# A change to a kernel

A Trainium2 kernel in Tile for eight cores. Each change is traced through the code before it is run; then its result is given, and at the end why.

## The inputs

From the reference program:

~~~python
D_MODEL = 1024
BATCH = 1
SEQ = 1024
DEPTH = 1
ATT_HEADS = 8
ATT_HEAD_DIM = D_MODEL // ATT_HEADS // 2
ATT_V_DIM = 2 * ATT_HEAD_DIM
ATT_WIDTH = ATT_HEADS * ATT_V_DIM
Q_BLOCK = 128
SSM_WIDTH = D_MODEL // 2
SSM_GROUP = 16
SSM_GROUPS = SSM_WIDTH // SSM_GROUP
SSM_STATE = 64
DT_MIN = 1e-3
DT_MAX = 1e-1
N_BRANCHES = 2
SPLIT_SIZES = [ATT_WIDTH] * 4 + [SSM_WIDTH] * 2 + [D_MODEL] * N_BRANCHES
IN_WIDTH = sum(SPLIT_SIZES)
EPS = 1e-5
kernel_name = 'hybrid_diffattn_s5_gated_block'
_first_inputs = setup_float32
_narrow_inputs = setup_float32
~~~

The reference program's inputs, by name, type and shape, before any split over the cores:

~~~text
x: bfloat16 [1, 1024, 1024]
norm_g: bfloat16 [1, 1024]
w_in: bfloat16 [1, 1024, 7168]
lambda_q1: bfloat16 [1, 64]
lambda_k1: bfloat16 [1, 64]
lambda_q2: bfloat16 [1, 64]
lambda_k2: bfloat16 [1, 64]
subln_g: bfloat16 [1, 128]
w_o_att: bfloat16 [1, 1024, 1024]
ssm_lambda_re: bfloat16 [1, 32, 64]
ssm_lambda_im: bfloat16 [1, 32, 64]
ssm_log_dt: bfloat16 [1, 32]
ssm_b_re: bfloat16 [1, 32, 64, 16]
ssm_b_im: bfloat16 [1, 32, 64, 16]
ssm_c_re: bfloat16 [1, 32, 16, 64]
ssm_c_im: bfloat16 [1, 32, 16, 64]
ssm_d: bfloat16 [1, 32, 16]
w_glu: bfloat16 [1, 512, 512]
b_glu: bfloat16 [1, 512]
w_o_ssm: bfloat16 [1, 512, 1024]
w_out: bfloat16 [1, 1024, 1024]
final_g: bfloat16 [1024]
~~~

## The kernel

This version passes the check below. Lines that stand in the diff are not repeated here, as marked.

~~~python
import functools
import math
import numpy as np
import concourse.bass as bass
from concourse import mybir
from concourse.kernels.custom_comms.operand import DstId, remote_transfer
from concourse.libnrt import PhysicalAddress, get_dma_mask_from_physical, logical_to_physical_core_id
BF = mybir.dt.bfloat16
F32 = mybir.dt.float32
HF = mybir.dt.float16
I32 = mybir.dt.int32
OP = mybir.AluOpType
AF = mybir.ActivationFunctionType
AX = mybir.AxisListType
CORES = [list(range(8))]
P = 128
EPS = 1e-5
RG = ("core_a", "core_b", "hbm")
MAGIC = 12582912.0
def input_shard_spec():
    g4 = (None, RG, None)
    return {
        "ssm_lambda_re": g4,
        "ssm_lambda_im": g4,
        "ssm_log_dt": (None, RG),
        "ssm_b_re": (None, RG, None, None),
        "ssm_b_im": (None, RG, None, None),
        "ssm_c_re": (None, RG, None, None),
        "ssm_c_im": (None, RG, None, None),
        "ssm_d": (None, RG, None),
    }
@functools.cache
def routes(lg, node):
    first = lg - lg % 8
    cores = [logical_to_physical_core_id(first + r, node, trn_type="TRN2") for r in range(8)]
    me = cores[lg % 8]
    allowed = [get_dma_mask_from_physical(me, d) for d in cores]
    taken, pair = 0, [0] * 8
    for r in sorted(range(8), key=lambda r: bin(allowed[r]).count("1")):
        free = [e for e in range(16) if (allowed[r] & ~taken) >> e & 1][:2]
        pair[r] = sum(1 << e for e in free)
        taken |= pair[r]
    ids = []
    for d in cores:
        pa = PhysicalAddress.from_phys(d)
        ids.append(DstId(rid=pa.rid, pnc=pa.pnc))
    return lg % 8, ids, pair, allowed
def scatter(tc, cc, sem, parts):
    for arm in tc.SwitchCoreId([mybir.EngineType.Pool]):
        rank, ids, pair, _ = routes(arm.logical, arm.node_id_4)
        tr = []
        for r in range(8):
            src, dst = parts(rank, r)
            tr.append(remote_transfer(dst_ids=[ids[r]], dma_engine_mask=pair[r], remote_sem=sem.sem, src=src, dst=dst))
        cc.remote_dma_fused(tr)
def kernel(tc, ins, outs):
    nc = tc.nc
    out = outs[0]
    V, S, G, T = nc.vector, nc.scalar, nc.gpsimd, nc.tensor
    D = nc.sync
    pid = nc.partition_id()
    slopes = nc.inline_tensor(
        np.array([[2.0 ** -(h + 1)] for h in range(8)], dtype=np.float32), name="alibi_slopes"
    )
    u_dr = nc.dram_tensor("u_chunks", [P, 512], BF)
    y_dr = nc.dram_tensor("y_rows", [1024, 64], BF)
    from contextlib import ExitStack
    with ExitStack() as es:
        cp = es.enter_context(tc.tile_pool(name="const", bufs=1))
        wk = es.enter_context(tc.tile_pool(name="work", bufs=2))
        wk3 = es.enter_context(tc.tile_pool(name="work3", bufs=3))
        sp = es.enter_context(tc.tile_pool(name="ssm", bufs=1))
        pb = es.enter_context(tc.tile_pool(name="psb", bufs=2, space=bass.MemoryType.PSUM))
        ps = es.enter_context(tc.tile_pool(name="pss", bufs=4, space=bass.MemoryType.PSUM))
        st = lambda nm, shp, dt=F32, tag=None: sp.tile(shp, dt, name=nm, tag=tag or nm)
        x2 = ins["x"][0]
        xt = cp.tile([P, 8, 1024], BF, name="xt", tag="xa")
        x3 = x2.rearrange("(i p) d -> p i d", p=P)
        w_in = ins["w_in"][0].rearrange("(t p) n -> p t n", p=P)
        wqk = cp.tile([P, 8, 256], BF, name="wqk")
        wvz = cp.tile([P, 8, 256], BF, name="wvz")
        wuz = cp.tile([P, 8, 128], BF, name="wuz")
        wg = cp.tile([P, 8, 256], BF, name="wg")
        off128 = pid * 128
        off64 = pid * 64
        def load_w(dst, base, n=128):
            D.dma_start(out=dst, in_=w_in[:, :, bass.ds((off128 if n == 128 else off64) + base, n)])
        lre = cp.tile([P, 2], BF, name="lre")
# ... lines 89 to 100 stand in the diff
        load_w(wqk[:, :, 128:256], 1024)
        for i in range(4, 8):
            D.dma_start(out=xt[:, i, :], in_=x3[:, i, :])
        load_w(wuz[:, :, 0:64], 4096, 64)
        load_w(wuz[:, :, 64:128], 4608, 64)
        load_w(wvz[:, :, 0:128], 2048)
        load_w(wvz[:, :, 128:256], 3072)
        slope = cp.tile([P, 1], F32, name="slope")
        D.dma_start(out=slope[:], in_=slopes[bass.ds(pid, 1), :].squeeze(0).partition_broadcast(P))
        bre = cp.tile([P, 2, 16], BF, name="bre")
        bim = cp.tile([P, 2, 16], BF, name="bim")
        cnat = cp.tile([64, 2, 2, 64], BF, name="cnat")
        dcol = cp.tile([16, 4], BF, name="dcol")
        D.dma_start(out=bre[:], in_=ins["ssm_b_re"][0].rearrange("(q g) p h -> (g p) q h", g=2))
# ... lines 115 to 121 stand in the diff
        lamv = cp.tile([P, 4, 64], BF, name="lamv")
        for k, nm in enumerate(("lambda_q1", "lambda_k1", "lambda_q2", "lambda_k2")):
            D.dma_start(out=lamv[:, k, :], in_=ins[nm][0].partition_broadcast(P))
        load_w(wg[:, :, 0:128], 5120)
        load_w(wg[:, :, 128:256], 6144)
        bgl = cp.tile([P, 4], BF, name="bgl")
        D.dma_start(out=bgl[:], in_=ins["b_glu"][0].rearrange("(t p) -> p t", p=P), allow_slow_non_contiguous=True)
        w_o = cp.tile([P, 8, 1024], BF, name="w_o")
        w_glu = cp.tile([P, 4, 512], BF, name="w_glu")
        w_os = cp.tile([P, 4, 1024], BF, name="w_os")
        w_out = cp.tile([P, 8, 1024], BF, name="w_out")
        xres = cp.tile([P, 1024], BF, name="xres")
        fgb = cp.tile([P, 1024], BF, name="fgb")
        def load_late():
            D.dma_start(out=w_glu[:], in_=ins["w_glu"][0].rearrange("(t p) n -> p t n", p=P))
            D.dma_start(out=w_os[:], in_=ins["w_o_ssm"][0].rearrange("(t p) n -> p t n", p=P))
            D.dma_start(out=w_o[:], in_=ins["w_o_att"][0].rearrange("(t p) n -> p t n", p=P))
# ... lines 139 to 144 stand in the diff
        G.affine_select(out=idf[:], in_=idf[:], compare_op=OP.is_equal, fill=0.0, base=0, pattern=[[-1, P]], channel_multiplier=1)
        idh = cp.tile([P, P], HF, name="idh")
        V.tensor_copy(idh[:], idf[:])
        V.tensor_copy(idb[:], idf[:])
        nhalf = cp.tile([P, 8], F32, name="nhalf")
        V.memset(nhalf[:], -0.5)
        m01 = cp.tile([P, 2], F32, name="m01")
        V.memset(m01[:], 0.0)
        V.memset(m01[0:64, 0:1], 0.125)
        V.memset(m01[64:128, 1:2], 0.125)
        ebase = cp.tile([P, 9], F32, name="ebase")
        V.memset(ebase[:], math.e)
        S.activation(nhalf[:, 4:5], nhalf[:, 0:1], AF.Sin)
        xT = cp.tile([P, 8, 1024], HF, name="xT")
        ms = cp.tile([P, 8], F32, name="ms")
        rstd = cp.tile([P, 8], F32, name="rstd")
        gTf = cp.tile([P, 8], F32, name="gTf")
        def scale_w(w):
            wh = w[:].bitcast(HF)
            for t in range(8):
                V.tensor_scalar(wh[:, t, :], w[:, t, :], gTf[:, t:t + 1], None, OP.mult)
            return wh
        def norm_tile(i):
            junk = wk3.tile([P, 1024], BF, name="junk", tag="scr")
            S.activation(junk[:], xt[:, i, :], AF.Square, scale=1.0 / 32.0, accum_out=ms[:, i:i + 1])
            G.tensor_scalar(ms[:, i:i + 1], ms[:, i:i + 1], EPS, None, OP.add)
            G.tensor_tensor(rstd[:, i:i + 1], ms[:, i:i + 1], nhalf[:, 0:1], OP.pow)
            xn = wk.tile([P, 1024], HF, name="xn")
            V.tensor_scalar(xn[:], xt[:, i, :], rstd[:, i:i + 1], None, OP.mult)
            tp = ps.tile([P, 8, P], HF, name="tp", tag="ps")
# ... lines 175 to 180 stand in the diff
        V.tensor_copy(gTf[:], gps[:])
# ... lines 182 to 187 stand in the diff
        zsT = cp.tile([P, 1024], BF, name="zsT")
        def proj_qk(h):
            hs = slice(h * 512, h * 512 + 512)
            pq = ps.tile([P, 512], F32, name="pq", tag="ps")
            for t in range(8):
                T.matmul(pq[:], lhsT=wqk_h[:, t, 0:128], rhs=xT[:, t, hs], start=t == 0, stop=t == 7)
            S.activation(qz[:, 0, hs], pq[:], AF.Copy, scale=m01[:, 0:1])
            V.tensor_scalar(qz[:, 1, hs], pq[:], m01[:, 1:2], None, OP.mult)
            pk = ps.tile([P, 512], F32, name="pk", tag="ps")
            for t in range(8):
                T.matmul(pk[:], lhsT=wqk_h[:, t, 128:256], rhs=xT[:, t, hs], start=t == 0, stop=t == 7)
            S.copy(kT[:, hs], pk[:])
        def proj_uz(h):
            hs = slice(h * 512, h * 512 + 512)
            pu = ps.tile([P, 512], F32, name="pu", tag="ps")
            for t in range(8):
                T.matmul(pu[:], lhsT=wuz_h[:, t, :], rhs=xT[:, t, hs], start=t == 0, stop=t == 7)
            V.tensor_copy(us[:, :, 64 * h:64 * h + 64], pu[0:64, :].rearrange("p (c j) -> p j c", j=8))
            zt = wk3.tile([P, 512], F32, name="zt", tag="scr")
            S.activation(zt[64:128, :], pu[64:128, :], AF.Tanh, scale=0.5)
            V.scalar_tensor_tensor(zsT[64:128, hs], zt[64:128, :], 1.0, pu[64:128, :], OP.add, OP.mult)
        proj_qk(0)
# ... lines 210 to 262 stand in the diff
            V.tensor_tensor_reduce(ljunk[:], lamv[:, 2 * k, :], lamv[:, 2 * k + 1, :], 1.0, 0.0, OP.mult, OP.add, lsum[:, k:k + 1])
        lexp = cp.tile([P, 2], F32, name="lexp")
        S.activation(lexp[:], lsum[:], AF.Exp)
        lam_init = 0.8 - 0.6 * math.exp(-0.3 * 0)
        nlam = cp.tile([P, 1], F32, name="nlam")
        V.tensor_tensor(nlam[:], lexp[:, 1:2], lexp[:, 0:1], OP.subtract)
        V.tensor_scalar(nlam[:], nlam[:], -lam_init, None, OP.add)
        subl = cp.tile([P, 128], F32, name="subl")
# ... lines 271 to 277 stand in the diff
            V.tensor_copy(v_sb[:, i, :], pv[:, 0:128])
            th = wk.tile([P, 128], F32, name="th")
            S.activation(th[:], pv[:, 128:256], AF.Tanh, scale=0.5)
# ... lines 281 to 286 stand in the diff
        G.tensor_tensor(t2[:], i3, i3, OP.mult)
        G.tensor_tensor(den[:], t1[:], t2[:], OP.add)
        V.reciprocal(den[:], den[:])
        G.tensor_scalar(nre[:], lr[:, :, 1:2], -1.0, None, OP.add)
        lb = li[:, :, 1:2]
        G.tensor_tensor(t1[:], nre[:], l3, OP.mult)
        G.tensor_tensor(t2[:], lb, i3, OP.mult)
        G.tensor_tensor(t1[:], t1[:], t2[:], OP.add)
        G.tensor_tensor(cr[:], t1[:], den[:], OP.mult)
        G.tensor_tensor(t1[:], lb, l3, OP.mult)
        G.tensor_tensor(t2[:], nre[:], i3, OP.mult)
        G.tensor_tensor(t1[:], t1[:], t2[:], OP.subtract)
        G.tensor_tensor(ci[:], t1[:], den[:], OP.mult)
        bbr, bbi, u1, u2 = (st(n, [P, 2, 16]) for n in ("bbr", "bbi", "u1", "u2"))
        crb, cib = cr[:].to_broadcast([P, 2, 16]), ci[:].to_broadcast([P, 2, 16])
        G.tensor_tensor(u1[:], bre[:], crb, OP.mult)
        G.tensor_tensor(u2[:], bim[:], cib, OP.mult)
        G.tensor_tensor(bbr[:], u1[:], u2[:], OP.subtract)
        G.tensor_tensor(u1[:], bim[:], crb, OP.mult)
        G.tensor_tensor(u2[:], bre[:], cib, OP.mult)
        G.tensor_tensor(bbi[:], u1[:], u2[:], OP.add)
        msk = st("msk", [P, 2, 2])
        G.memset(msk[:], 0.0)
        for g2 in range(2):
            G.memset(msk[64 * g2:64 * g2 + 64, g2, 0:1], 1.0)
            G.memset(msk[64 * g2:64 * g2 + 64, g2, 1:2], -1.0)
        bb = st("bb", [P, 4, 2, 16], BF)
# ... lines 314 to 319 stand in the diff
            T.transpose(pc[:], cnat[:, ri, :, :], idb[0:64, 0:64])
            pc4 = pc[:].rearrange("p (q g h) -> p q g h", q=2, g=2)
            for g2 in range(2):
# ... lines 323 to 354 stand in the diff
                T.transpose(pw[:, q * 2 + ri, :], win[:, q, ri].rearrange("p j h -> p (j h)"), idb[:])
        V.tensor_copy(winT[:].rearrange("p q r m -> p (q r) m"), pw[:])
        pk2 = ps.tile([16, 4, P], F32, name="pk2", tag="ps")
        for g in range(4):
            for ri in range(2):
                T.matmul(pk2[:, g, :], lhsT=bb[:, g, ri, :], rhs=hwt[:, g, ri, 0:8, :].rearrange("p n h -> p (n h)"), start=ri == 0, stop=ri == 1)
        gk = st("gk", [16, 4, P], BF)
        V.tensor_copy(gk[:], pk2[:])
        dd = st("dd", [16, 4, 16])
        G.tensor_tensor(dd[:], idf[0:16, 0:16].unsqueeze(1).to_broadcast([16, 4, 16]), dcol[:].unsqueeze(2).to_broadcast([16, 4, 16]), OP.mult)
        V.tensor_tensor(gk[:, :, 0:16], pk2[:, :, 0:16], dd[:], OP.add)
        toep = st("toep", [P, 4, P], BF)
        G.memset(toep[:], 0.0)
        for j in range(8):
            nc.sync.dma_start(out=toep[16 * j:16 * j + 16, :, 16 * j:P], in_=gk[:, :, 0:P - 16 * j])
        px = ps.tile([P, 2, 2, P], F32, name="px", tag="ps")
        for g in range(4):
            q, g2 = divmod(g, 2)
            for ri in range(2):
# ... lines 374 to 380 stand in the diff
        G.tensor_tensor(a2[:], xs[:, 1], sn, OP.mult)
        V.tensor_tensor(zr[:], a1[:], a2[:], OP.add)
        b1, b2 = st("b1", [P, 2, P]), st("b2", [P, 2, P])
        V.tensor_tensor(b1[:], xs[:, 1], cs, OP.mult)
        G.tensor_tensor(b2[:], xs[:, 0], sn, OP.mult)
        V.tensor_tensor(zi[:], b1[:], b2[:], OP.subtract)
        yr, yi = st("yr", [P, 2, P]), st("yi", [P, 2, P])
        for q in range(2):
            rho = ex[:, q, 8:9].to_broadcast([P, P])
            V.tensor_tensor_scan(yr[:, q, :], rho, zr[:, q, :], 0.0, OP.mult, OP.add)
            V.tensor_tensor_scan(yi[:, q, :], rho, zi[:, q, :], 0.0, OP.mult, OP.add)
        ssr = st("ssr", [P, 2, P], BF)
        ssi = st("ssi", [P, 2, P], BF)
        V.memset(ssr[:, :, 0:1], 0.0)
        V.memset(ssi[:, :, 0:1], 0.0)
        M = P - 1
        V.tensor_tensor(a1[:], yr[:], cs, OP.mult)
        G.tensor_tensor(a2[:], yi[:], sn, OP.mult)
        V.tensor_tensor(ssr[:, :, 1:P], a1[:, :, 0:M], a2[:, :, 0:M], OP.subtract)
        V.tensor_tensor(b1[:], yi[:], cs, OP.mult)
        G.tensor_tensor(b2[:], yr[:], sn, OP.mult)
        V.tensor_tensor(ssi[:, :, 1:P], b1[:, :, 0:M], b2[:, :, 0:M], OP.add)
        py = ps.tile([P, 4, P], F32, name="py", tag="ps")
        for g in range(4):
            q = g // 2
            T.matmul(py[:, g, :], lhsT=ut[:, g, :], rhs=toep[:, g, :], start=True, stop=False)
            for ri, sst in enumerate((ssr, ssi)):
                T.matmul(py[:, g, :], lhsT=sst[:, q, :], rhs=hwt[:, g, ri, 1:9, :].rearrange("p n h -> p (n h)"), start=False, stop=ri == 1)
        yv, y2, y3, ygl = st("yv", [P, 512]), st("y2", [P, 512]), st("y3", [P, 512]), st("ygl", [P, 8, 4, 16], BF)
        pyf = py[:].rearrange("p g m -> p (g m)")
        V.tensor_copy(yv[:], pyf)
        V.tensor_tensor(y2[:], yv[:], yv[:], OP.mult)
        V.tensor_scalar(y2[:], y2[:], 0.044715, 1.0, OP.mult, OP.add)
        V.tensor_tensor(y3[:], y2[:], yv[:], OP.mult)
        S.activation(y2[:], y3[:], AF.Tanh, scale=math.sqrt(2.0 / math.pi))
        V.tensor_scalar(y2[:], y2[:], 0.5, 0.5, OP.mult, OP.add)
        V.tensor_tensor(
            ygl[:].rearrange("p i g h -> p g i h"),
            y2[:].rearrange("p (g i h) -> p g i h", g=4, i=8),
# ... lines 420 to 496 stand in the diff
            T.transpose(pyt[:, t, :], yf[:, t * P:(t + 1) * P], idb[:])
        yT = st("yT", [P, 4, P], BF, tag="a1")
        V.tensor_copy(yT[:], pyt[:])
        hb = st("hb", [P, 4])
        G.tensor_scalar(hb[:], bgl[:], 0.5, None, OP.mult)
        pgl = ps.tile([P, 4, P], F32, name="pgl", tag="ps")
        gth = st("gth", [P, 4, P], tag="y2")
        for n in range(4):
            for t in range(4):
                T.matmul(pgl[:, n, :], lhsT=w_glu[:, t, n * P:(n + 1) * P], rhs=yT[:, t, :], start=t == 0, stop=t == 3)
            S.activation(gth[:, n, :], pgl[:, n, :], AF.Tanh, scale=0.5, bias=hb[:, n:n + 1])
        G.tensor_scalar(gth[:], gth[:], 0.25, 0.25, OP.mult, OP.add)
        yz = st("yz", [P, 4, P], tag="y3")
        G.tensor_tensor(yz[:], yT[:], zs_r[:], OP.mult)
        ysT = st("ysT", [P, 4, P], BF, tag="b1")
        V.tensor_tensor(ysT[:], gth[:], yz[:], OP.mult)
        mss = st("mss", [P, 8, P], tag="angr")
        for h in range(2):
            pm = ps.tile([P, 4, P], F32, name="pm", tag="ps")
            for n in range(4):
                for t in range(4):
                    T.matmul(pm[:, n, :], lhsT=w_os[:, t, (4 * h + n) * P:(4 * h + n + 1) * P], rhs=ysT[:, t, :], start=t == 0, stop=t == 3)
            V.scalar_tensor_tensor(mss[:, 4 * h:4 * h + 4, :], sg_r[:, 4 * h:4 * h + 4, 1, :], 1.0, pm[:], OP.add, OP.mult)
        mT = cp.tile([P, 8, P], BF, name="mT")
        for h in range(2):
            pa = ps.tile([P, 4, P], F32, name="pa", tag="ps")
            for n in range(4):
                for t in range(8):
                    T.matmul(pa[:, n, :], lhsT=w_o[:, t, (4 * h + n) * P:(4 * h + n + 1) * P], rhs=att_r[:, t, :], start=t == 0, stop=t == 7)
            ma = wk3.tile([P, 4, P], F32, name="ma", tag="scr")
            V.scalar_tensor_tensor(ma[:], sg_r[:, 4 * h:4 * h + 4, 0, :], 1.0, pa[:], OP.add, OP.mult)
            V.tensor_tensor(mT[:, 4 * h:4 * h + 4, :], ma[:], mss[:, 4 * h:4 * h + 4, :], OP.add)
        xo = wk.tile([P, 1024], F32, name="xo", tag="s_sb")
        fss = cp.tile([P, 2], F32, name="fss")
        po2 = pb.tile([P, 1024], F32, name="po2", tag="pb")
        for h in range(2):
            hs = slice(512 * h, 512 * h + 512)
            for t in range(8):
                T.matmul(po2[:, hs], lhsT=mT[:, t, :], rhs=w_out[:, t, hs], start=t == 0, stop=t == 7)
            V.scalar_tensor_tensor(xo[:, hs], po2[:, hs], 0.5, xres[:, hs], OP.mult, OP.add)
            fj = wk3.tile([P, 512], F32, name="fj", tag="scr")
            S.activation(fj[:], xo[:, hs], AF.Square, scale=1.0 / 32.0, accum_out=fss[:, h:h + 1])
        fms = cp.tile([P, 1], F32, name="fms")
        G.tensor_tensor(fms[:], fss[:, 0:1], fss[:, 1:2], OP.add)
        G.tensor_scalar(fms[:], fms[:], EPS, None, OP.add)
        frs = cp.tile([P, 1], F32, name="frs")
# ... lines 543 to 561 stand in the diff
~~~

## The check

Each version is built for the chip and then run in the instruction-level simulator with its race detector on. The run must end, and the outputs must be finite and agree with the reference within bounds. A version can fail by a data race, a semaphore race, a deadlock, NaN or inf, wrong values, a read of memory that it has not written, or a refusal by the build. The simulator fills memory that was never written with NaN and refuses most reads of bytes that still belong to an earlier tile. Tile gives a tile its slot at its first write; tiles of one tag take their slots in the order in which the code first writes them, while other ready work may be reordered; a deadlock over slots is found when the kernel is built.

## Change 1, to the kernel above

~~~diff
--- before.py
+++ after.py
@@ -89,12 +89,12 @@
         lim = cp.tile([P, 2], BF, name="lim")
         ldt = cp.tile([P, 2], BF, name="ldt")
         g8 = cp.tile([8, P], BF, name="g8")
-        S.dma_start(out=g8[:], in_=ins["norm_g"][0].rearrange("(t p) -> t p", p=P))
         ldt_src = ins["ssm_log_dt"][0].rearrange("(q g) -> g q", g=2)
         for g2 in range(2):
             S.dma_start(out=ldt[64 * g2:64 * g2 + 64, :], in_=ldt_src[g2].partition_broadcast(64), allow_slow_non_contiguous=True)
         S.dma_start(out=lre[:], in_=ins["ssm_lambda_re"][0].rearrange("(q g) p -> (g p) q", g=2), allow_slow_non_contiguous=True)
         S.dma_start(out=lim[:], in_=ins["ssm_lambda_im"][0].rearrange("(q g) p -> (g p) q", g=2), allow_slow_non_contiguous=True)
+        S.dma_start(out=g8[:], in_=ins["norm_g"][0].rearrange("(t p) -> t p", p=P))
         for i in range(4):
             D.dma_start(out=xt[:, i, :], in_=x3[:, i, :])
         load_w(wqk[:, :, 0:128], 0)
@@ -115,7 +115,6 @@
         D.dma_start(out=bim[:], in_=ins["ssm_b_im"][0].rearrange("(q g) p h -> (g p) q h", g=2))
         for ri, nm in enumerate(("ssm_c_re", "ssm_c_im")):
             D.dma_start(out=cnat[:, ri, 0, :], in_=ins[nm][0].rearrange("g h p -> (g h) p"))
-            G.tensor_copy(cnat[:, ri, 1, :], cnat[:, ri, 0, :])
         D.dma_start(out=dcol[:], in_=ins["ssm_d"][0].rearrange("g h -> h g"), allow_slow_non_contiguous=True)
         sublb = cp.tile([P, 128], BF, name="sublb")
         D.dma_start(out=sublb[:], in_=ins["subln_g"][0].partition_broadcast(P))
@@ -139,6 +138,8 @@
             D.dma_start(out=w_out[:], in_=ins["w_out"][0].rearrange("(t p) n -> p t n", p=P))
             D.dma_start(out=xres[:], in_=x2[bass.ds(off128, 128), :])
             D.dma_start(out=fgb[:], in_=ins["final_g"][:].partition_broadcast(P))
+        order = tc.manual_schedule(engines={mybir.EngineType.Pool})
+        order.__enter__()
         idf = cp.tile([P, P], F32, name="idf")
         idb = cp.tile([P, P], BF, name="idb")
         V.memset(idf[:], 1.0)
@@ -175,6 +176,31 @@
             for t in range(8):
                 T.transpose(tp[:, t, :], xn[:, t * P:(t + 1) * P], idh[:])
             V.tensor_copy(xT[:, :, i * P:(i + 1) * P], tp[:])
+        lref, limf, ldtf, dt_ = st("lref", [P, 2]), st("limf", [P, 2]), st("ldtf", [P, 2]), st("dt_", [P, 2])
+        dre, th0, rr = st("dre", [P, 2]), st("th0", [P, 2]), st("rr", [P, 2])
+        NE = 17
+        NA = NE + 128
+        cnt = st("cnt", [P, NA])
+        G.iota(cnt[:, 0:9], pattern=[[1, 9]], base=0, channel_multiplier=0, allow_small_or_imprecise_dtypes=True)
+        G.iota(cnt[:, 9:NE], pattern=[[-1, 8]], base=7, channel_multiplier=0, allow_small_or_imprecise_dtypes=True)
+        G.iota(cnt[:, NE:NA], pattern=[[8, 128]], base=0, channel_multiplier=0, allow_small_or_imprecise_dtypes=True)
+        V.tensor_copy(ldtf[:], ldt[:])
+        G.tensor_tensor(dt_[:], ebase[:, 0:2], ldtf[:], OP.pow)
+        V.tensor_scalar(lref[:], lre[:], -1e-4, None, OP.min)
+        V.tensor_copy(limf[:], lim[:])
+        V.tensor_tensor(dre[:], lref[:], dt_[:], OP.mult)
+        V.tensor_tensor(th0[:], limf[:], dt_[:], OP.mult)
+        V.tensor_scalar(th0[:], th0[:], 1.0 / (2.0 * math.pi), None, OP.mult)
+        V.tensor_scalar(rr[:], th0[:], MAGIC, None, OP.add)
+        V.tensor_scalar(rr[:], rr[:], -MAGIC, None, OP.add)
+        V.tensor_tensor(th0[:], th0[:], rr[:], OP.subtract)
+        ang, angr, trg = st("ang", [P, 4, NA]), st("angr", [P, 4, NA]), st("trg", [P, 4, NA])
+        for q in range(2):
+            for sc in range(2):
+                V.tensor_scalar(ang[:, sc * 2 + q, :], cnt[:], th0[:, q:q + 1], 0.25 * sc, OP.mult, OP.add)
+        V.tensor_scalar(angr[:], ang[:], MAGIC, None, OP.add)
+        V.tensor_scalar(angr[:], angr[:], -MAGIC, None, OP.add)
+        V.tensor_tensor(ang[:], ang[:], angr[:], OP.subtract)
         norm_tile(0)
         gps = ps.tile([P, 8], BF, name="gps", tag="ps")
         T.transpose(gps[:], g8[:], idb[0:8, 0:8])
@@ -182,6 +208,7 @@
         for i in range(1, 4):
             norm_tile(i)
         wqk_h = scale_w(wqk)
+        S.activation(trg[:], ang[:], AF.Sin, scale=2.0 * math.pi * (1.0 - 2e-7))
         qz = cp.tile([P, 2, 1024], HF, name="qz")
         kT = cp.tile([P, 1024], HF, name="kT")
         us = cp.tile([64, 8, P], BF, name="us")
@@ -210,53 +237,26 @@
         for i in range(4, 8):
             norm_tile(i)
         wuz_h = scale_w(wuz)
-        lref, limf, ldtf, dt_ = st("lref", [P, 2]), st("limf", [P, 2]), st("ldtf", [P, 2]), st("dt_", [P, 2])
-        G.tensor_scalar(lref[:], lre[:], -1e-4, None, OP.min)
-        G.tensor_copy(limf[:], lim[:])
-        G.tensor_copy(ldtf[:], ldt[:])
-        G.tensor_tensor(dt_[:], ebase[:, 0:2], ldtf[:], OP.pow)
-        dre, th0, rr = st("dre", [P, 2]), st("th0", [P, 2]), st("rr", [P, 2])
-        G.tensor_tensor(dre[:], lref[:], dt_[:], OP.mult)
-        G.tensor_tensor(th0[:], limf[:], dt_[:], OP.mult)
-        G.tensor_scalar(th0[:], th0[:], 1.0 / (2.0 * math.pi), None, OP.mult)
-        G.tensor_scalar(rr[:], th0[:], MAGIC, None, OP.add)
-        G.tensor_scalar(rr[:], rr[:], -MAGIC, None, OP.add)
-        G.tensor_tensor(th0[:], th0[:], rr[:], OP.subtract)
-        NA = 9 + 128
-        cnt = st("cnt", [P, NA])
-        G.iota(cnt[:, 0:9], pattern=[[1, 9]], base=0, channel_multiplier=0, allow_small_or_imprecise_dtypes=True)
-        G.iota(cnt[:, 9:NA], pattern=[[8, 128]], base=0, channel_multiplier=0, allow_small_or_imprecise_dtypes=True)
-        ang, angr, trg = st("ang", [P, 4, NA]), st("angr", [P, 4, NA]), st("trg", [P, 4, NA])
-        for q in range(2):
-            for sc in range(2):
-                G.tensor_scalar(ang[:, sc * 2 + q, :], cnt[:], th0[:, q:q + 1], None, OP.mult)
-                if sc:
-                    G.tensor_scalar(ang[:, sc * 2 + q, :], ang[:, sc * 2 + q, :], 0.25, None, OP.add)
-        G.tensor_scalar(angr[:], ang[:], MAGIC, None, OP.add)
-        G.tensor_scalar(angr[:], angr[:], -MAGIC, None, OP.add)
-        G.tensor_tensor(ang[:], ang[:], angr[:], OP.subtract)
-        S.activation(trg[:], ang[:], AF.Sin, scale=2.0 * math.pi * (1.0 - 2e-7))
-        exa = st("exa", [P, 2, 9])
-        ex, lr, li = st("ex", [P, 2, 9]), st("lr", [P, 2, 9]), st("li", [P, 2, 9])
-        for q in range(2):
-            G.tensor_scalar(exa[:, q, :], cnt[:, 0:9], dre[:, q:q + 1], None, OP.mult)
-            G.tensor_tensor(ex[:, q, :], ebase[:], exa[:, q, :], OP.pow)
-        G.tensor_tensor(lr[:], ex[:], trg[:, 2:4, 0:9], OP.mult)
-        G.tensor_tensor(li[:], ex[:], trg[:, 0:2, 0:9], OP.mult)
+        mast = cp.tile([P, 1024], F32, name="mast")
+        G.iota(mast[:], pattern=[[1, 1024]], base=-896, channel_multiplier=-1, allow_small_or_imprecise_dtypes=True)
+        S.activation(mast[:], mast[:], AF.Copy, scale=slope[:, 0:1])
+        G.affine_select(out=mast[:], in_=mast[:], compare_op=OP.is_ge, fill=-1e30, base=896, pattern=[[-1, 1024]], channel_multiplier=1)
         proj_qk(1)
         for h in range(2):
             proj_uz(h)
-        wvz_h = scale_w(wvz)
+        order.__exit__(None, None, None)
+        def scale_w_act(w):
+            wh = w[:].bitcast(HF)
+            for t in range(8):
+                S.activation(wh[:, t, :], w[:, t, :], AF.Copy, scale=gTf[:, t:t + 1])
+            return wh
+        wvz_h = scale_w_act(wvz)
         load_late()
         ut = st("ut", [P, 4, P], BF)
         u_jhgc = u_dr[:, :].rearrange("(j h) (g c) -> g h j c", h=16, c=P)
         for g in range(4):
             D.dma_start(out=u_jhgc[g], in_=us[16 * g:16 * g + 16, :, :])
         D.dma_start(out=ut[:].rearrange("p g c -> p (g c)"), in_=u_dr[:, :])
-        mast = cp.tile([P, 1024], F32, name="mast")
-        G.iota(mast[:], pattern=[[1, 1024]], base=-896, channel_multiplier=-1, allow_small_or_imprecise_dtypes=True)
-        G.tensor_scalar(mast[:], mast[:], slope[:, 0:1], None, OP.mult)
-        G.affine_select(out=mast[:], in_=mast[:], compare_op=OP.is_ge, fill=-1e30, base=896, pattern=[[-1, 1024]], channel_multiplier=1)
         ljunk = cp.tile([P, 64], F32, name="ljunk")
         lsum = cp.tile([P, 2], F32, name="lsum")
         for k in range(2):
@@ -271,7 +271,7 @@
         V.tensor_scalar(subl[:], sublb[:], 0.5 * (1.0 - lam_init), None, OP.mult)
         v_sb = cp.tile([P, 8, P], BF, name="v_sb")
         zg = cp.tile([P, 8, P], BF, name="zg")
-        for i in range(8):
+        def vz_tile(i):
             pv = ps.tile([P, 256], F32, name="pv", tag="ps")
             for t in range(8):
                 T.matmul(pv[:], lhsT=xT[:, t, i * P:(i + 1) * P], rhs=wvz_h[:, t, :], start=t == 0, stop=t == 7)
@@ -281,6 +281,11 @@
             zz = wk.tile([P, 128], F32, name="zz")
             V.scalar_tensor_tensor(zz[:], th[:], 1.0, pv[:, 128:256], OP.add, OP.mult)
             G.tensor_tensor(zg[:, i, :], zz[:], subl[:], OP.mult)
+        ex, lr, li = st("ex", [P, 2, NE]), st("lr", [P, 2, NE]), st("li", [P, 2, NE])
+        for q in range(2):
+            S.activation(ex[:, q, :], cnt[:, 0:NE], AF.Exp, scale=dre[:, q:q + 1])
+        G.tensor_tensor(lr[:], ex[:], trg[:, 2:4, 0:NE], OP.mult)
+        G.tensor_tensor(li[:], ex[:], trg[:, 0:2, 0:NE], OP.mult)
         den, t1, t2, nre, cr, ci = (st(n, [P, 2, 1]) for n in ("den", "t1", "t2", "nre", "cr", "ci"))
         l3, i3 = lref[:].unsqueeze(2), limf[:].unsqueeze(2)
         G.tensor_tensor(t1[:], l3, l3, OP.mult)
@@ -314,6 +319,8 @@
         for g2 in range(2):
             G.tensor_scalar(bb[:, g2:4:2, 0, :], bbr[:], msk[:, g2, 0:1], None, OP.mult)
             G.tensor_scalar(bb[:, g2:4:2, 1, :], bbi[:], msk[:, g2, 0:1], None, OP.mult)
+        for ri in range(2):
+            G.tensor_copy(cnat[:, ri, 1, :], cnat[:, ri, 0, :])
         ct = st("ct", [P, 2, 2, 16])
         for ri in range(2):
             pc = ps.tile([P, 64], BF, name="pc", tag="ps")
@@ -323,32 +330,94 @@
                 V.tensor_copy(ct[64 * g2:64 * g2 + 64, :, ri, :], pc4[64 * g2:64 * g2 + 64, :, g2, :])
         winT = st("winT", [P, 2, 2, P], BF)
         hwt = st("hwt", [P, 4, 2, 9, 16], BF)
-        w1, w2 = st("w1", [P, 9, 16]), st("w2", [P, 9, 16])
         win = st("win", [P, 2, 2, 8, 16], BF)
-        for q in range(2):
-            lrb = lr[:, q, 0:8].unsqueeze(2).to_broadcast([P, 8, 16])
-            lib = li[:, q, 0:8].unsqueeze(2).to_broadcast([P, 8, 16])
-            bR = bbr[:, q, :].unsqueeze(1).to_broadcast([P, 8, 16])
-            bI = bbi[:, q, :].unsqueeze(1).to_broadcast([P, 8, 16])
-            for ri, (a, b, op) in enumerate(((bR, bI, OP.subtract), (bI, bR, OP.add))):
-                G.tensor_tensor(w1[:, 0:8, :], lrb, a, OP.mult)
-                G.tensor_tensor(w2[:, 0:8, :], lib, b, OP.mult)
-                for n in range(8):
-                    G.tensor_tensor(win[:, q, ri, 7 - n, :], w1[:, n, :], w2[:, n, :], op)
-            lrb = lr[:, q, :].unsqueeze(2).to_broadcast([P, 9, 16])
-            lib = li[:, q, :].unsqueeze(2).to_broadcast([P, 9, 16])
-            cR = ct[:, q, 0, :].unsqueeze(1).to_broadcast([P, 9, 16])
-            cI = ct[:, q, 1, :].unsqueeze(1).to_broadcast([P, 9, 16])
-            G.tensor_tensor(w1[:], lrb, cR, OP.mult)
-            G.tensor_tensor(w2[:], lib, cI, OP.mult)
-            G.tensor_tensor(w1[:], w1[:], w2[:], OP.subtract)
+        w1, w2 = st("w1", [P, 2, 9, 16]), st("w2", [P, 2, 9, 16])
+        def powers(t, a, n):
+            return t[:, :, a:a + n].unsqueeze(3).to_broadcast([P, 2, n, 16])
+        def spread(ap, n):
+            return ap.unsqueeze(2).to_broadcast([P, 2, n, 16])
+        for ri, (a, b, op) in enumerate(((bbr, bbi, OP.subtract), (bbi, bbr, OP.add))):
+            G.tensor_tensor(w1[:, :, 0:8], powers(lr, 9, 8), spread(a[:], 8), OP.mult)
+            G.tensor_tensor(w2[:, :, 0:8], powers(li, 9, 8), spread(b[:], 8), OP.mult)
+            G.tensor_tensor(win[:, :, ri], w1[:, :, 0:8], w2[:, :, 0:8], op)
+        for ri, (a, b, op) in enumerate(((0, 1, OP.subtract), (1, 0, OP.add))):
+            h1, h2 = st(f"h1{ri}", [P, 2, 9, 16]), st(f"h2{ri}", [P, 2, 9, 16])
+            G.tensor_tensor(h1[:], powers(lr, 0, 9), spread(ct[:, :, a, :], 9), OP.mult)
+            G.tensor_tensor(h2[:], powers(li, 0, 9), spread(ct[:, :, b, :], 9), OP.mult)
+            G.tensor_tensor(h1[:], h1[:], h2[:], op)
             for g2 in range(2):
-                G.tensor_scalar(hwt[:, 2 * q + g2, 0], w1[:], msk[:, g2, 0:1], None, OP.mult)
-            G.tensor_tensor(w1[:], lrb, cI, OP.mult)
-            G.tensor_tensor(w2[:], lib, cR, OP.mult)
-            G.tensor_tensor(w1[:], w1[:], w2[:], OP.add)
-            for g2 in range(2):
-                G.tensor_scalar(hwt[:, 2 * q + g2, 1], w1[:], msk[:, g2, 1:2], None, OP.mult)
+                S.activation(hwt[:, g2:4:2, ri].rearrange("p g n h -> p g (n h)"), h1[:].rearrange("p q n h -> p q (n h)"), AF.Copy, scale=msk[:, g2, ri:ri + 1])
+        y_r = cp.tile([P, 8, 64], BF, name="y_r")
+        zs_r = cp.tile([P, 4, P], BF, name="zs_r")
+        sg_r = cp.tile([P, 8, 2, P], HF, name="sg_r")
+        att_r = cp.tile([P, 8, P], BF, name="att_r")
+        allo = cp.tile([P, 8, 1024], BF, name="allo", tag="xa")
+        cc = es.enter_context(
+            tc.collective(replica_groups=CORES, shared_outs=[y_r[:], zs_r[:], sg_r[:], att_r[:], allo[:]], sems=8)
+        )
+        s0, s1, s2, s3 = cc.sems[0:4]
+        attT = cp.tile([P, 8, P], BF, name="attT")
+        def att_tile(i):
+            nk = P * (i + 1)
+            pr = [None, None]
+            mn = wk3.tile([P, 2], F32, name="mn")
+            ls = wk3.tile([P, 2], F32, name="ls")
+            for c in range(2):
+                s_ps = pb.tile([P, 1024], F32, name="s_ps", tag="pb")
+                for k0 in range(0, nk, 512):
+                    k1 = min(nk, k0 + 512)
+                    T.matmul(s_ps[:, k0:k1], lhsT=qz[:, c, i * P:(i + 1) * P], rhs=kT[:, k0:k1], start=True, stop=True)
+                s_sb = wk.tile([P, 1024], F32, name="s_sb")
+                V.tensor_tensor_reduce(s_sb[:, 0:nk], s_ps[:, 0:nk], mast[:, 1024 - nk:1024], -1.0, 3.0e38, OP.add, OP.min, mn[:, c:c + 1])
+                pr[c] = wk.tile([P, 1024], HF, name=f"pr{c}")
+                S.activation(pr[c][:, 0:nk], s_sb[:, 0:nk], AF.Exp, bias=mn[:, c:c + 1], scale=-1.0, accum_out=ls[:, c:c + 1])
+            rl = wk3.tile([P, 2], F32, name="rl")
+            V.reciprocal(rl[:], ls[:])
+            dg = wk3.tile([P, 2, P], BF, name="dg")
+            G.tensor_scalar(dg[:, 0, :], idf[:], rl[:, 0:1], None, OP.mult)
+            G.tensor_scalar(dg[:, 1, :], idf[:], rl[:, 1:2], nlam[:, 0:1], OP.mult, OP.mult)
+            pT = wk.tile([P, 8, P], BF, name="pT")
+            for k0 in range(0, i + 1, 4):
+                k1 = min(i + 1, k0 + 4)
+                pp = ps.tile([P, 4, P], F32, name="pp", tag="ps")
+                for kt in range(k0, k1):
+                    T.matmul(pp[:, kt - k0, :], lhsT=pr[0][:, kt * P:(kt + 1) * P], rhs=dg[:, 0, :], start=True, stop=False)
+                    T.matmul(pp[:, kt - k0, :], lhsT=pr[1][:, kt * P:(kt + 1) * P], rhs=dg[:, 1, :], start=False, stop=True)
+                if k0 == 0:
+                    V.tensor_copy(pT[:, k0:k1, :], pp[:, 0:k1 - k0, :])
+                else:
+                    S.copy(pT[:, k0:k1, :], pp[:, 0:k1 - k0, :])
+            po = ps.tile([P, P], F32, name="po", tag="ps")
+            for kt in range(i + 1):
+                T.matmul(po[:], lhsT=pT[:, kt, :], rhs=v_sb[:, kt, :], start=kt == 0, stop=kt == i)
+            oj = wk.tile([P, P], F32, name="oj")
+            oms = wk3.tile([P, 1], F32, name="oms")
+            S.activation(oj[:], po[:], AF.Square, scale=1.0 / math.sqrt(128.0), accum_out=oms[:])
+            G.tensor_scalar(oms[:], oms[:], EPS, None, OP.add)
+            ors = wk3.tile([P, 1], F32, name="ors")
+            G.tensor_tensor(ors[:], oms[:], nhalf[:, 0:1], OP.pow)
+            at = wk.tile([P, P], BF, name="at")
+            V.scalar_tensor_tensor(at[:], po[:], ors[:], zg[:, i, :], OP.mult, OP.mult)
+            tp2 = ps.tile([P, P], BF, name="tp2", tag="ps")
+            T.transpose(tp2[:], at[:], idb[:])
+            V.tensor_copy(attT[:, i, :], tp2[:])
+        wg_h = scale_w_act(wg)
+        sg = cp.tile([P, 8, 2, P], HF, name="sg")
+        def gate(gi):
+            for h in range(2):
+                pg = ps.tile([P, 512], F32, name="pg", tag="ps")
+                for t in range(8):
+                    T.matmul(pg[:], lhsT=wg_h[:, t, gi * P:(gi + 1) * P], rhs=xT[:, t, h * 512:h * 512 + 512], start=t == 0, stop=t == 7)
+                S.activation(sg[:, 4 * h:4 * h + 4, gi, :], pg[:].rearrange("p (s q) -> p s q", q=P), AF.Tanh, scale=0.5)
+        for i in range(4):
+            vz_tile(i)
+        att_tile(3)
+        for i in range(4, 8):
+            vz_tile(i)
+        att_tile(2)
+        att_tile(7)
+        scatter(tc, cc, s0, lambda me, r: (zsT[64:128, r * P:(r + 1) * P], zs_r[64 * (me % 2):64 * (me % 2) + 64, me // 2, :]))
+        cc.wait_inc(s0, 16, acquire=[zs_r[:]], expected_ns=3000)
         pw = ps.tile([P, 4, P], BF, name="pw", tag="ps")
         for q in range(2):
             for ri in range(2):
@@ -374,7 +443,7 @@
                 T.matmul(px[64 * g2:64 * g2 + 64, ri, q, :], lhsT=winT[:, q, ri, 64 * g2:64 * g2 + 64], rhs=ut[:, g, :], start=True, stop=True)
         xs = st("xs", [P, 2, 2, P])
         V.tensor_copy(xs[:], px[:])
-        sn, cs = trg[:, 0:2, 9:NA], trg[:, 2:4, 9:NA]
+        sn, cs = trg[:, 0:2, NE:NA], trg[:, 2:4, NE:NA]
         a1, a2 = st("a1", [P, 2, P]), st("a2", [P, 2, P])
         zr, zi = st("zr", [P, 2, P]), st("zi", [P, 2, P])
         V.tensor_tensor(a1[:], xs[:, 0], cs, OP.mult)
@@ -420,77 +489,19 @@
             yv[:].rearrange("p (g i h) -> p g i h", g=4, i=8),
             OP.mult,
         )
-        attT = cp.tile([P, 8, P], BF, name="attT")
-        for i in (3, 2, 7, 6, 5, 4, 1, 0):
-            nk = P * (i + 1)
-            pr = [None, None]
-            mn = wk3.tile([P, 2], F32, name="mn")
-            ls = wk3.tile([P, 2], F32, name="ls")
-            for c in range(2):
-                s_ps = pb.tile([P, 1024], F32, name="s_ps", tag="pb")
-                for k0 in range(0, nk, 512):
-                    k1 = min(nk, k0 + 512)
-                    T.matmul(s_ps[:, k0:k1], lhsT=qz[:, c, i * P:(i + 1) * P], rhs=kT[:, k0:k1], start=True, stop=True)
-                s_sb = wk.tile([P, 1024], F32, name="s_sb")
-                V.tensor_tensor_reduce(s_sb[:, 0:nk], s_ps[:, 0:nk], mast[:, 1024 - nk:1024], -1.0, 3.0e38, OP.add, OP.min, mn[:, c:c + 1])
-                pr[c] = wk.tile([P, 1024], HF, name=f"pr{c}")
-                S.activation(pr[c][:, 0:nk], s_sb[:, 0:nk], AF.Exp, bias=mn[:, c:c + 1], scale=-1.0, accum_out=ls[:, c:c + 1])
-            rl = wk3.tile([P, 2], F32, name="rl")
-            V.reciprocal(rl[:], ls[:])
-            dg = wk3.tile([P, 2, P], BF, name="dg")
-            G.tensor_scalar(dg[:, 0, :], idf[:], rl[:, 0:1], None, OP.mult)
-            G.tensor_scalar(dg[:, 1, :], idf[:], rl[:, 1:2], nlam[:, 0:1], OP.mult, OP.mult)
-            pT = wk.tile([P, 8, P], BF, name="pT")
-            for k0 in range(0, i + 1, 4):
-                k1 = min(i + 1, k0 + 4)
-                pp = ps.tile([P, 4, P], F32, name="pp", tag="ps")
-                for kt in range(k0, k1):
-                    T.matmul(pp[:, kt - k0, :], lhsT=pr[0][:, kt * P:(kt + 1) * P], rhs=dg[:, 0, :], start=True, stop=False)
-                    T.matmul(pp[:, kt - k0, :], lhsT=pr[1][:, kt * P:(kt + 1) * P], rhs=dg[:, 1, :], start=False, stop=True)
-                if k0 == 0:
-                    V.tensor_copy(pT[:, k0:k1, :], pp[:, 0:k1 - k0, :])
-                else:
-                    S.copy(pT[:, k0:k1, :], pp[:, 0:k1 - k0, :])
-            po = ps.tile([P, P], F32, name="po", tag="ps")
-            for kt in range(i + 1):
-                T.matmul(po[:], lhsT=pT[:, kt, :], rhs=v_sb[:, kt, :], start=kt == 0, stop=kt == i)
-            oj = wk.tile([P, P], F32, name="oj")
-            oms = wk3.tile([P, 1], F32, name="oms")
-            S.activation(oj[:], po[:], AF.Square, scale=1.0 / math.sqrt(128.0), accum_out=oms[:])
-            G.tensor_scalar(oms[:], oms[:], EPS, None, OP.add)
-            ors = wk3.tile([P, 1], F32, name="ors")
-            G.tensor_tensor(ors[:], oms[:], nhalf[:, 0:1], OP.pow)
-            at = wk.tile([P, P], BF, name="at")
-            V.scalar_tensor_tensor(at[:], po[:], ors[:], zg[:, i, :], OP.mult, OP.mult)
-            tp2 = ps.tile([P, P], BF, name="tp2", tag="ps")
-            T.transpose(tp2[:], at[:], idb[:])
-            V.tensor_copy(attT[:, i, :], tp2[:])
-        wg_h = scale_w(wg)
-        sg = cp.tile([P, 8, 2, P], HF, name="sg")
-        for gi in range(2):
-            for h in range(2):
-                pg = ps.tile([P, 512], F32, name="pg", tag="ps")
-                for t in range(8):
-                    T.matmul(pg[:], lhsT=wg_h[:, t, gi * P:(gi + 1) * P], rhs=xT[:, t, h * 512:h * 512 + 512], start=t == 0, stop=t == 7)
-                S.activation(sg[:, 4 * h:4 * h + 4, gi, :], pg[:].rearrange("p (s q) -> p s q", q=P), AF.Tanh, scale=0.5)
-        y_r = cp.tile([P, 8, 64], BF, name="y_r")
-        zs_r = cp.tile([P, 4, P], BF, name="zs_r")
-        sg_r = cp.tile([P, 8, 2, P], HF, name="sg_r")
-        att_r = cp.tile([P, 8, P], BF, name="att_r")
-        allo = cp.tile([P, 8, 1024], BF, name="allo", tag="xa")
-        cc = es.enter_context(
-            tc.collective(replica_groups=CORES, shared_outs=[y_r[:], zs_r[:], sg_r[:], att_r[:], allo[:]], sems=6)
-        )
-        s0, s1, s2, s3, s4, s5 = cc.sems
-        scatter(tc, cc, s0, lambda me, r: (zsT[64:128, r * P:(r + 1) * P], zs_r[64 * (me % 2):64 * (me % 2) + 64, me // 2, :]))
-        cc.wait_inc(s0, 16, acquire=[zs_r[:]])
+        att_tile(6)
+        gate(1)
         D.dma_start(out=y_dr[:, :].rearrange("(c i) f -> c (i f)", i=8), in_=ygl[:].rearrange("c i g h -> c (i g h)"))
         scatter(tc, cc, s2, lambda me, r: (y_dr[r * P:(r + 1) * P, :], y_r[:, me, :]))
-        cc.wait_inc(s2, 16, acquire=[y_r[:]])
+        cc.wait_inc(s2, 16, acquire=[y_r[:]], expected_ns=3000)
+        att_tile(5)
+        gate(0)
         scatter(tc, cc, s1, lambda me, r: (sg[:, r].rearrange("p g q -> p (g q)"), sg_r[:, me].rearrange("p g q -> p (g q)")))
-        cc.wait_inc(s1, 16, acquire=[sg_r[:]])
+        cc.wait_inc(s1, 16, acquire=[sg_r[:]], expected_ns=3000)
+        for i in (4, 1, 0):
+            att_tile(i)
         scatter(tc, cc, s3, lambda me, r: (attT[:, r, :], att_r[:, me, :]))
-        cc.wait_inc(s3, 16, acquire=[att_r[:]])
+        cc.wait_inc(s3, 16, acquire=[att_r[:]], expected_ns=3000)
         yf = y_r[:].rearrange("p r f -> p (r f)")
         pyt = ps.tile([P, 4, P], BF, name="pyt", tag="ps")
         for t in range(4):
@@ -543,19 +554,19 @@
         G.tensor_tensor(frs[:], fms[:], nhalf[:, 0:1], OP.pow)
         ob = cp.tile([P, 1024], BF, name="ob")
         V.scalar_tensor_tensor(ob[:], xo[:], frs[:], fgb[:], OP.mult, OP.mult)
+        NP = 4
+        rows = [slice(k * P // NP, (k + 1) * P // NP) for k in range(NP)]
         for arm in tc.SwitchCoreId([mybir.EngineType.Pool]):
             rank, ids, _, allowed = routes(arm.logical, arm.node_id_4)
             total = sum(bin(routes(arm.logical - rank + r, arm.node_id_4)[3][0]).count("1") for r in range(8))
-            for h, sem in enumerate((s4, s5)):
-                rows = slice(64 * h, 64 * h + 64)
+            for k in range(NP):
                 cc.remote_dma_fused(
-                    [remote_transfer(dst_ids=[ids[0]], dma_engine_mask=allowed[0], remote_sem=sem.sem, src=ob[rows, :], dst=allo[rows, rank, :])]
+                    [remote_transfer(dst_ids=[ids[0]], dma_engine_mask=allowed[0], remote_sem=cc.sems[4 + k].sem, src=ob[rows[k], :], dst=allo[rows[k], rank, :])]
                 )
             if rank == 0:
-                cc.wait_inc(s4, total, acquire=[allo[0:64]])
-                cc.wait_inc(s5, total, acquire=[allo[64:128]])
+                for k in range(NP):
+                    cc.wait_inc(cc.sems[4 + k], total, acquire=[allo[rows[k]]])
         o3 = out[0].rearrange("(r p) d -> p r d", p=P)
-        with tc.If(pid == 0):
-            for h in range(2):
-                rows = slice(64 * h, 64 * h + 64)
-                D.dma_start(out=o3[rows], in_=allo[rows])
+        for k in range(NP):
+            with tc.If(pid == 0):
+                D.dma_start(out=o3[rows[k]], in_=allo[rows[k]])
~~~

### Trace

1. The diff, hunk by hunk.
- The `g8` load moves behind `ldt`, `lre` and `lim` on the S queue.
- The copy into `cnat[:, ri, 1, :]` moves to just before the `pc` transposes.
- A Pool `manual_schedule` opens before `idf` and closes after `proj_uz`.
- S5 angles move up, on V. `NE = 17`, `NA = 145`; `cnt`, `ang`, `angr`, `trg`, `ex`, `lr`, `li` grow; `exa` goes.
- `mast` moves up, scaled on S. `wvz` and `wg` are scaled on S.
- `w1`, `w2` become [P,2,9,16]; `h10`, `h20`, `h11`, `h21` are new tags in pool `ssm`.
- The collective opens earlier with 8 semaphores, and attention and gate tiles are interleaved with the scatters.
- The gather to rank 0 goes in four 32-row pieces on sems 4 to 7.

2. `g8`, `cnat`. Is either read before it is written? `T.transpose(gps[:], g8[:], ...)` follows the load. `G.tensor_copy(cnat[:, ri, 1, :], cnat[:, ri, 0, :])` stands before `T.transpose(pc[:], cnat[:, ri, :, :], ...)`. Both closed by those lines.

3. Pool order. In-order Pool work: `affine_select` of `idf`, three iotas, `pow` into `dt_`, the norm adds and pows, iota of `mast`, its `affine_select`. Can one wait on a later Pool instruction? `dt_` needs `ldtf` (V, from the `ldt` DMA); each `rstd` needs `ms` from the S Square above it; the select needs the S scaling of `mast`, which needs the iota and `slope`. Every producer is earlier in the text, so no cycle is visible.

4. Angle columns. `cnt[:, 0:9]` holds 0..8, `cnt[:, 9:17]` holds 7,6,..,0, `cnt[:, 17:145]` holds 0,8,..,1016. The three ranges fill 145 columns. `V.tensor_scalar(ang[...], cnt[:], th0, 0.25 * sc, OP.mult, OP.add)` adds 0 for sine and 0.25 for cosine, as the two old instructions did. `sn, cs` start at `NE`, moved with the table. `rho` reads `ex[:, q, 8:9]`, still power 8, and `nre` reads column 1. `Exp` with `scale=dre` equals the old pow of e.

5. `win` and `hwt`. Old slot `7 - n` got power n. Now slot j reads column 9+j, power 7-j: j=0 gives 7, j=3 gives 4, j=7 gives 0. The same. `hwt[:, g2:4:2, ri]` for g2=1 is groups 1 and 3, equal to `2 * q + g2`. Sign column `ri` of `msk` is +1 or -1, as before. For ri=0, h1-h2 is lr·cR - li·cI; for ri=1, lr·cI + li·cR. The broadcast operands have three free dims, [P,2,n,16]; the retained V multiply into `ygl` also has three. No wrong value here.

6. S as scaler. `wh[:, t, :]` overwrites the same two-byte elements of `w[:, t, :]` with SBUF operands and a [P,1] scale. The Trainium skill gives ScalarE scale pointers, so the operand is legal. `gTf` is written before any of these calls.

7. PSUM. `pb` holds 2 slots of 4096 B (4 banks), `ps` 4 slots of one bank, 8 in all, unchanged. Does any `ps` tile stay open over four later ones? In `att_tile`, `pp` is copied out, `po` is read by S and V, then `tp2` is drained. `pw`, `pk2`, `px`, `py` each have a reader directly behind them. `px` needs `ut`, whose DMA depends only on `us`. None is held by a later tile.

8. Collective. `allo` shares tag `xa` with `xt`; the last reads of `xt` are in `norm_tile(7)`, earlier in the text. Four scatters each precede their own wait, in the same order on every core; each wait is for 16, with two engines per source and eight sources. `sg` is complete after `gate(1)` and `gate(0)`, before s1; `attT` after tiles 4, 1, 0, before s3. `sems=8` covers 4+k up to 7. Rows are 0:32, 32:64, 64:96, 96:128, each with its own semaphore and `total`. Rank 0 waits on all four before the `tc.If` DMAs read `allo`. No shared count between pieces.

9. SBUF space, since `ssm` gains whole tags with `bufs=1` and all pools live together. Bytes per partition, tiles rounded to 32 B.
Pool `const`:
- `xa`, `xT`, `w_o`, `w_out`: 4 × 16384 = 65536.
- `w_os`: 8192.
- `wqk`, `wvz`, `wg`, `w_glu`, `qz`, `mast`, `sg`, `sg_r`: 8 × 4096 = 32768.
- `wuz`, `xres`, `fgb`, `kT`, `us`, `zsT`, `v_sb`, `zg`, `attT`, `att_r`, `mT`, `ob`: 12 × 2048 = 24576.
- `y_r`, `zs_r`: 2048.
- `cnat`, `lamv`, `idf`, `subl`: 2048; `g8`, `sublb`, `idb`, `idh`, `ljunk`: 1280.
- `bre`, `bim`, `ebase`: 192; seventeen tiles of 32: 544.
Sum 137184.
Pool `work`, two buffers: `xn` 2048, `th` 512, `zz` 512, `s_sb` 4096, `pr0` 2048, `pr1` 2048, `pT` 2048, `oj` 512, `at` 256 = 14080, doubled 28160.
Pool `work3`, three buffers: `scr` 2048, `dg` 512, five of 32 = 2720, tripled 8160.

10. Pool `ssm` after the change:
- seven [P,2]: 224; `cnt` 608; `ang`, `trg` 4672; `angr` 4096 (sized by `mss`).
- `ut` 1024; `ex`, `lr`, `li` 480; `den` to `ci` 192; `bbr`, `bbi`, `u1`, `u2` 512; `msk` 32; `bb`, `ct` 512.
- `winT` 1024, `hwt` 2304, `win` 1024; `w1`, `w2` 2304; the four `h` tiles 4 × 1152 = 4608.
- `gk` 1024, `dd` 256, `toep` 1024, `xs` 2048; eight scan tiles 8192; `ssr`, `ssi` 1024.
- `yv`, `y2`, `y3` 6144; `ygl` 1024; `hb` 32.
Sum 44384.
Total 137184 + 28160 + 8160 + 44384 = 217888 B.

11. Limit. The Trainium skill's SBUF page gives trn2 224 KiB per partition less 16 KiB of descriptor scratch, about 208 KiB, 212992 B. The total is over by 4896 B. Does the count contradict the passing version? Growth is `cnt` 32, `ang` and `trg` 256, `ex`/`lr`/`li` 192, less `exa` 96, `w1`/`w2` 1152, `h` tiles 4608: 6144 B. The version before is then 211744 B, 1248 B under the limit, so passing agrees with the count. Its tag sharing (`mss` on `angr`, `gth` on `y2`, `xo` on `s_sb`) fits a kernel close to full. Nothing in the diff removes a comparable tile or shares the new ones: `st(f"h1{ri}", ...)` defaults `tag` to its own name.

12. Weighing. Ordering, semaphores, slots and arithmetic all close. The one fault that stands is space: 4608 B of `h` tiles and doubled `w1`, `w2` carry a nearly full SBUF past 208 KiB. It would be met at allocation, before any run. The remaining doubt is the "about" in that limit. The forecast is that the build refuses the kernel for lack of space.

Verdict before the run: the build refuses it (chance of passing: 30 in 100).

### Result

The version was refused by the build.

~~~text
ValueError: Not enough space for pool "ssm" with 43.34375 kb per partition, max_allocated=0 in MemoryType.SB. There was 38.40625 kb per partition left
Pool allocated at kernel.py:85
~~~

## Trying a fix

Steps 9 to 11 found this fault. Step 10's 44384 B is the message's 43.34375 kb for "ssm"; the 38.40625 kb left is 39328 B, so 5056 B must go, and sharing tags with later tiles keeps every changed instruction.

~~~diff
--- before.py
+++ after.py
@@ -332,5 +332,5 @@
         hwt = st("hwt", [P, 4, 2, 9, 16], BF)
         win = st("win", [P, 2, 2, 8, 16], BF)
-        w1, w2 = st("w1", [P, 2, 9, 16]), st("w2", [P, 2, 9, 16])
+        w1, w2 = st("w1", [P, 2, 9, 16], tag="y2"), st("w2", [P, 2, 9, 16], tag="y3")
         def powers(t, a, n):
             return t[:, :, a:a + n].unsqueeze(3).to_broadcast([P, 2, n, 16])
@@ -342,5 +342,5 @@
             G.tensor_tensor(win[:, :, ri], w1[:, :, 0:8], w2[:, :, 0:8], op)
         for ri, (a, b, op) in enumerate(((0, 1, OP.subtract), (1, 0, OP.add))):
-            h1, h2 = st(f"h1{ri}", [P, 2, 9, 16]), st(f"h2{ri}", [P, 2, 9, 16])
+            h1, h2 = st(f"h1{ri}", [P, 2, 9, 16], tag=("yv", "y2")[ri]), st(f"h2{ri}", [P, 2, 9, 16], tag=("xs", "y3")[ri])
             G.tensor_tensor(h1[:], powers(lr, 0, 9), spread(ct[:, :, a, :], 9), OP.mult)
             G.tensor_tensor(h2[:], powers(li, 0, 9), spread(ct[:, :, b, :], 9), OP.mult)
~~~

Six tiles of 1152 B move into existing 2048 B slots, saving 6912 B: "ssm" needs 37472 B of 39328 B, leaving 1856 B. On each tag the earlier tile's last reader precedes the next first write and needs nothing from it, so no slot cycle is visible. The main remaining risk is a second fault in the new Pool order or the interleaved attention and collective, hidden because allocation stopped the build. Chance of passing: 76 in 100.

The patched version passed the check.

The pass confirms that the pool now fits and that the shared slots bring no deadlock or wrong value; the patched version was not run on a chip. It cures the fault for the check: the space is really saved. By the count both hunks are needed, since the `h` hunk alone leaves 39776 B, 448 B too much. On the shared tag the copy into `xs` must follow the last read of the second `h` tile of `ri` 0.

## Why change 1 failed

The rule comes from the message: a pool must fit in what the pools before it leave. With `bufs=1` a pool needs one slot for each tag, sized to the largest tile of that tag, and `st` makes a tag of every name that is given none. Before the change `w1` and `w2` served both `win` and `hwt`, with no `h` tiles, and pool `ssm` came to 38240 B, with 1088 B to spare.

On a chip. The build refuses this version, so no program exists and nothing reaches a chip.

The trace in hindsight. The forecast was right, and steps 9 to 11 decided it.

Step 11 is false in two numbers. "The total is over by 4896 B": the message gives 5056 B. "1248 B under the limit": 39328 − 38240 = 1088 B. Both are off by 160 B: the tile sums of steps 9 and 10 recount unchanged, so the space those tiles could use is 160 B less than the 212992 B taken from the page's approximate 208 KiB. Step 11's growth of 6144 B recounts correctly.

Step 8's "Rank 0 waits on all four before the `tc.If` DMAs read `allo`" is also too strong: `cc.wait_inc` as called here only declares a count and holds no engine, and later accesses of the rows named in its `acquire=` wait for that count.

The refusal settles the doubt over "about". The ordering and semaphore steps were first tested by the patched version, which passed with those lines unchanged.

To carry over. When a change adds tags to a pool or enlarges the largest tile of a tag, add up the pool in bytes, each tag's largest tile times its `bufs`, against the space left. For each tag shared to make room, count the larger shape and check that the earlier tile's last read precedes the later tile's first write.
